# A change to a kernel

A Trainium2 kernel in raw Bass for eight cores. Each change is traced through the code before it is run; then its result is given, and at the end why.

## The inputs

From the reference program:

~~~python
D_MODEL = 2048
BATCH = 8
SEQ = 2048
DEPTH = 1
RET_HEADS = 4
RET_HEAD_DIM = 256
RET_WIDTH = RET_HEADS * RET_HEAD_DIM
RET_CHUNK = 128
RET_ROPE_THETA = 10000.0
MOBA_HEADS = 8
MOBA_HEAD_DIM = 128
MOBA_WIDTH = MOBA_HEADS * MOBA_HEAD_DIM
MOBA_BLOCK = 256
MOBA_TOPK = 3
MOBA_Q_CHUNK = 64
ROPE_THETA = 500000.0
ROT_DIM = MOBA_HEAD_DIM // 4
D_FF = 5632
CONV_WIDTH = 3
EPS = 1e-6
IN_SIZES = (RET_WIDTH, RET_WIDTH, RET_WIDTH, RET_WIDTH,
            MOBA_WIDTH, MOBA_WIDTH, MOBA_WIDTH,
            D_MODEL, D_MODEL)
IN_TOTAL = sum(IN_SIZES)
def setup_inputs(seed: int = 0) -> dict:
    key = jax.random.key(seed)
    ks = jax.random.split(key, 14)
    f32 = jnp.float32
    def normal(k, shape, scale):
        return jax.random.normal(k, shape, f32) * scale
    def gain(k, shape):
        return 1.0 + 0.05 * jax.random.normal(k, shape, f32)
    return {
        "x": jax.random.normal(ks[0], (BATCH, SEQ, D_MODEL), f32),
        "attn_norm_w": gain(ks[1], (DEPTH, D_MODEL)),
        "w_in": normal(ks[2], (DEPTH, D_MODEL, IN_TOTAL), D_MODEL ** -0.5),
        "ret_norm_w": gain(ks[3], (DEPTH, RET_WIDTH)),
        "w_ret_up": normal(ks[4], (DEPTH, RET_WIDTH, D_MODEL), RET_WIDTH ** -0.5),
        "w_moba_up": normal(ks[5], (DEPTH, MOBA_WIDTH, D_MODEL), MOBA_WIDTH ** -0.5),
        "w_out": normal(ks[6], (DEPTH, D_MODEL, D_MODEL), D_MODEL ** -0.5),
        "ffn_norm_w": gain(ks[7], (DEPTH, D_MODEL)),
        "w_ffn_up": normal(ks[8], (DEPTH, D_MODEL, 2 * D_FF), D_MODEL ** -0.5),
        "conv_w": normal(ks[9], (DEPTH, CONV_WIDTH, 2 * D_FF), CONV_WIDTH ** -0.5),
        "conv_b": normal(ks[10], (DEPTH, 2 * D_FF), 0.01),
        "w_ffn_down": normal(ks[11], (DEPTH, D_FF, D_MODEL), D_FF ** -0.5),
        "final_norm_w": gain(ks[12], (D_MODEL,)),
    }
~~~

## The kernel

This version passes the check below. Parts that the changes do not touch are left out, as marked.

~~~python
import math
from contextlib import ExitStack
import numpy as np
import ml_dtypes
import concourse.bass as bass
import concourse.mybir as mybir
from concourse.bass_utils import run_bass_kernel_spmd
F32 = mybir.dt.float32
BF16 = mybir.dt.bfloat16
AF = mybir.ActivationFunctionType
ALU = mybir.AluOpType
AX = mybir.AxisListType
S = 2048
D = 2048
NT = 16
KC = 16
# ... lines 17 to 32 left out
    def mark(self, *event):
        self.n += self.step
        self.counts[event] = self.n
        return self.sem, self.step
    def also(self, *event):
        self.counts[event] = self.n
    def at(self, *event):
        return self.sem, (self.counts[event] if self.final else 1)
class Kern:
    pass
def _consts():
    c = {}
    bf = ml_dtypes.bfloat16
    c["c_ident"] = np.eye(128, dtype=np.float32).astype(bf)
    c["c_ones"] = np.ones((128, 128), np.float32).astype(bf)
    c["c_cm"] = np.where(np.arange(128)[None, :] <= np.arange(128)[:, None], 0.0, -1e30).astype(bf)
    pos = np.arange(S, dtype=np.float64)
    inv = 500000.0 ** (-np.arange(0, 32, 2, dtype=np.float64) / 32.0)
    ang = (pos[None, :].astype(np.float32) * inv[:, None].astype(np.float32)).astype(np.float32).astype(np.float64)
    c["c_mcos"] = np.concatenate([np.cos(ang)] * 4, 0).astype(np.float32)
    c["c_msin"] = np.concatenate([-np.sin(ang), np.sin(ang)] * 2, 0).astype(np.float32)
    pastneg = np.zeros((128, 16, 8), np.float32)
    past01 = np.zeros((128, 16, 8), np.float32)
    ownneg = np.full((128, 16, 8), -1e30, np.float32)
# ... lines 57 to 68 left out
    inv_r = 10000.0 ** (-np.arange(0, 256, 2, dtype=np.float64) / 256.0)
    ang_r = (pos[None, :].astype(np.float32) * inv_r[:, None].astype(np.float32)).astype(np.float32).astype(np.float64)
    c["c_rcos"] = np.cos(ang_r).astype(np.float32)
    c["c_rsin"] = np.sin(ang_r).astype(np.float32)
    rdt = np.zeros((128, 4, 128), np.float64)
    rzeta = np.zeros((128, 4), np.float64)
    repsq = np.zeros((128, 4, 512), np.float64)
    kk_ = np.arange(128, dtype=np.float64)
    gch = np.zeros((4,), np.float64)
    for h in range(4):
        lg = np.log1p(-np.exp2(-5.0 - h))
        causal = (kk_[:, None] <= kk_[None, :])
        rdt[:, h, :] = np.where(causal, np.exp(-lg * (kk_[:, None] + 1.0)) / 16.0, 0.0)
        rzeta[:, h] = np.exp(lg * (127.0 - kk_)) / 16.0
        eq = EPS / np.exp(2.0 * lg * (kk_ + 1.0))
        repsq[:, h, :] = np.tile(eq, 4)[None, :]
        gch[h] = np.exp(lg * 128.0)
    c["c_rdt"] = rdt.astype(np.float32)
    c["c_rzeta"] = rzeta.astype(np.float32)
    c["c_repsq"] = repsq.astype(np.float32)
# ... lines 89 to 99 left out
def lay(nc, k, base, specs):
    for name, shape, dtype in specs:
        k.tile[name] = nc.alloc_sbuf_tensor_at(name, list(shape), dtype, offset=base)
# ... lines 103 to 107 left out
def place_tiles(nc, k):
    k.tile = {}
    r = lay(nc, k, 16512, [("ident", [128, 128], BF16), ("ones", [128, 128], BF16), ("epst", [128, 1], F32)])
    a = lay(nc, k, r, ring("wring", NW, [128, KC, 128], BF16))
    h = lay(nc, k, a, [("hT", [128, KC, S], BF16)])
    f = lay(nc, k, h, [("m_cos", [64, S], F32), ("m_sin", [64, S], F32), ("m_cm", [128, 128], BF16),
                       ("m_pastneg", [128, 128], F32), ("m_past01", [128, 128], F32), ("m_ownneg", [128, 128], F32)]
            + ring("m_R", 2, [64, S], F32) + [("m_P", [64, S], F32)] + ring("m_qT", 2, [128, S], BF16)
# ... lines 116 to 118 left out
    lay(nc, k, f, [("m_qT2", [128, S], BF16), ("m_kT2", [128, S], BF16), ("m_vtok2", [128, NT, 130], BF16)]
        + ring("m_E", 2, [128, S], BF16) + ring("m_ET", 3, [128, 1024], BF16) + ring("m_oq", 2, [128, NT, 128], BF16)
        + ring("m_oout", 2, [128, S], BF16) + [
        ("m_s1", [128, 128], F32), ("m_cmp", [128, 1024], BF16), ("m_rank", [128, 128], F32)]
        + ring("m_selb", 2, [128, 128], F32) + ring("m_bm", 2, [128, 8], F32) + ring("m_max", 2, [128, 1], F32)
        + ring("m_bias", 2, [128, 8], F32) + [("m_seen", [128, 8], F32), ("m_km32", [128, 8], F32)]
        + ring("m_kmb", 2, [128, 8], BF16) + ring("m_rec", 2, [128, 3], F32))
# ... lines 126 to 135 left out
    m = lay(nc, k, w, [("o_wout0", [128, KC, 512], BF16), ("o_wout1", [128, KC, 512], BF16)])
    lay(nc, k, m, [("o_mgt0", [128, 14 * 128], BF16), ("o_mgt1", [128, 14 * 128], BF16)])
    lay(nc, k, a, [("h2T", [128, KC, S], BF16)])
    lay(nc, k, h, [("o_wout2", [128, KC, 512], BF16), ("o_wout3", [128, KC, 512], BF16)]
# ... lines 140 to 154 left out
    k.psum_full = one("psum_full")
    k.act_out = one("act_out")
    k.dve_out = one("dve_out")
# ... lines 158 to 177 left out
def weight_plan(k):
    d = k.dram
    plan = []
    for h in range(8):
        for what, off in (("mq", OFF_MQ), ("mk", OFF_MK), ("mv", OFF_MV)):
            plan.append(((what, h), d["w_in"], off // 128 + h, KC))
    for h in range(4):
        for what, off in (("rq", OFF_RQ), ("rk", OFF_RK), ("rv", OFF_RV), ("rg", OFF_RG)):
            for c in range(2):
                plan.append(((what, h, c), d["w_in"], off // 128 + h * 2 + c, KC))
    for c in range(KC):
        plan.append((("gr", c), d["w_in"], OFF_GR // 128 + c, KC))
        plan.append((("gm", c), d["w_in"], OFF_GM // 128 + c, KC))
        plan.append((("ru", c), d["w_ret_up"], c, 8))
        plan.append((("mu", c), d["w_moba_up"], c, 8))
    for c in range(NFF):
        plan.append((("fa", c), d["w_ffn_up"], c, KC))
        plan.append((("fb", c), d["w_ffn_up"], NFF + c, KC))
    k.w_plan = plan
# ... lines 197 to 210 stand in the diff
UNIT_AT = {u: n for n, u in enumerate(START_UNITS + [u for own in HEAD_UNITS for u in own])}
UNIT_OF = {n: u for u, n in UNIT_AT.items()}
# ... lines 213 to 236 stand in the diff
FILL_AT = bank_fills()
E_FILL = {x: n for n, x in enumerate(x for x in FILL_AT if x[0] == "E")}
def o_fill(s):
# ... lines 240 to 252 stand in the diff
    i = k.w_index[key]
    pe.wait_ge(*k.w_in[i % NW].at(*key))
    return k.tile[f"wring{i % NW}"]
def pe_norm_tile(pe, k, t):
    xn = k.tile[f"p_xn{t % 2}"]
    pe.wait_ge(*k.dve_out.at("p_xn", t))
    for half in range(2):
        bank = 2 + 2 * (t % 2) + half
        pv = k.ps[bank][:].bitcast(BF16)
        if t >= 2:
            pe.wait_ge(*(k.dve_out if half else k.act_out).at("p_hT", t - 2, half))
        for c8 in range(8):
            c = half * 8 + c8
            mm = pe.transpose(pv[:, c8 * 128:(c8 + 1) * 128], xn[:, c * 128:(c + 1) * 128], k.tile["ident"][:])
        mm.then_inc(*k.psum_full.mark("p_tr", t, half))
def pe_norm(pe, k):
    pe.wait_ge(*k.const_in.at("ident"))
    done = 0
    for s in range(20):
        if s < NT:
            pe_norm_tile(pe, k, s)
        while done < 24 and 2 * done < 3 * (s - 3):
            what, h, j = START_UNITS[done]
# ... lines 276 to 286 stand in the diff
        mm = pe.matmul(k.ps[bank][:, :], wt[:, kc, :], acts[:, kc, j * 512:(j + 1) * 512],
                       start=(kc == 0), stop=(kc == nk - 1))
    return mm
def pe_unit(pe, k, unit, part):
    what, h, j = unit
    T, n = k.tile, UNIT_AT[unit]
# ... lines 293 to 320 stand in the diff
    bank = 2 + n % 4
    lo, hi = 512 * c, min(512 * (c + 1), 128 * (t + 1))
    if n >= 4:
        pe.wait_ge(*k.act_out.at("m_exp", n - 4))
    else:
        pe.wait_ge(*k.act_out.at("p_hT", NT - 1, 0))
        pe.wait_ge(*k.dve_out.at("p_hT", NT - 1, 1))
    if t == 0:
        pe.wait_ge(*k.dve_out.at("m_rot", h))
    last = c == t // 4
    mm = pe.matmul(k.ps[bank][:, 0:hi - lo], T[f"m_qT{h % 3}"][:, t * 128:(t + 1) * 128], T[f"m_kT{h % 3}"][:, lo:hi],
                   start=True, stop=not last)
    if last:
        mm = pe.matmul(k.ps[bank][:, hi - lo - 128:hi - lo], T["ident"][:], T["m_cm"][:], start=False, stop=True)
    mm.then_inc(*k.psum_full.mark("m_S", n))
def pe_moba_t(pe, k, g, f):
    t, e = g % NT, FILL_AT["E", g, f]
# ... lines 338 to 345 stand in the diff
    mm.then_inc(*k.psum_full.mark("m_T", e))
def pe_moba_pv(pe, k, g, f):
    T, h, t = k.tile, g // NT, g % NT
    pe.wait_ge(*k.act_out.at("m_et", FILL_AT["E", g, f]))
    if f == 0:
        if t == 0:
            pe.wait_ge(*k.act_out.at("mv", h, 3))
            pe.wait_ge(*k.dve_out.at("m_vone"))
        if t % 3 == 0 and g > 0:
            pe.wait_ge(*k.dve_out.at("m_oq", g - 1))
    ef = E_FILL["E", g, f]
    o = k.ps[7][:, t % 3 * 129:t % 3 * 129 + 129]
    for i in range(8 * f, min(8 * f + 8, t + 1)):
        mm = pe.matmul(o, T[f"m_ET{ef % 3}"][:, i % 8 * 128:(i % 8 + 1) * 128], T[f"m_vtok{h % 3}"][:, i, 0:129],
                       start=(i == 0), stop=(i == t))
    mm.then_inc(*k.psum_full.mark("m_PV", ef))
    if f == t // 8:
        k.psum_full.also("m_O", g)
def pe_moba_otr(pe, k, h, half):
# ... lines 365 to 397 stand in the diff
def pe_ret_pair(pe, k, h, what, before):
    w0, w1 = pe_weights(pe, k, what, h, 0), pe_weights(pe, k, what, h, 1)
    for j in range(4):
        base = 2 * (j % 2)
        if j >= 2:
            pe.wait_ge(*(k.dve_out if what in ("rq", "rk") else k.act_out).at(what, h, j - 2))
        elif before is not None:
            pe.wait_ge(*(k.dve_out if before in ("rq", "rk") else k.act_out).at(before, h, j + 2))
        elif h >= 1:
            pe.wait_ge(*k.dve_out.at("r_or", h - 1, 3))
        pe_project(pe, k, w0, base, j, k.tile["hT"])
        pe_project(pe, k, w1, base + 1, j, k.tile["hT"]).then_inc(*k.psum_full.mark(what, h, j))
    k.psum_full.also("used", what, h, 0)
    k.psum_full.also("used", what, h, 1)
def pe_ret_tok(pe, k, h):
    T = k.tile
    for what, src in (("r_kTok", "r_kT"), ("r_vtok", "r_vT")):
        for g in range(4):
# ... lines 416 to 422 left out
            for t4 in range(4):
                for c in range(2):
                    n = t4 * 2 + c
                    t = g * 4 + t4
                    mm = pe.transpose(pv[:, n * 128:(n + 1) * 128], T[src][:, c, t * 128:(t + 1) * 128], T["ident"][:])
            mm.then_inc(*k.psum_full.mark(what, h, g))
def pe_ret_a(pe, k, h, n):
    T, st = k.tile, n % 2
# ... lines 431 to 435 left out
    for c in range(2):
        mm = pe.matmul(k.ps[st][:, 0:128], T["r_kT"][:, c, cs], T["r_qT"][:, c, cs], start=(c == 0), stop=(c == 1))
    mm.then_inc(*k.psum_full.mark("r_S", h, n))
    if n < NT - 1:
        if n >= 2:
            pe.wait_ge(*k.dve_out.at("r_W", h, n - 2))
        for c in range(2):
            mm = pe.matmul(k.ps[2 + st][:, c * 256:(c + 1) * 256], T["r_kTok"][:, n, c * 128:(c + 1) * 128],
                           T["r_vtok"][:, n, :], start=True, stop=True)
        mm.then_inc(*k.psum_full.mark("r_KV", h, n))
def pe_ret_b(pe, k, h, n):
    T, st = k.tile, n % 2
# ... lines 448 to 451 left out
    elif h >= 1:
# ... lines 453 to 455 left out
    for ec in range(2):
        reg = k.ps[4 + st][:, ec * 128:(ec + 1) * 128]
        mm = pe.matmul(reg, T["r_vtok"][:, n, ec * 128:(ec + 1) * 128], T[f"r_PT{st}"][:], start=True, stop=(n == 0))
        if n > 0:
            for c in range(2):
                mm = pe.matmul(reg, T[f"r_Wb{st}"][:, c * 256 + ec * 128:c * 256 + (ec + 1) * 128], T["r_qT"][:, c, cs],
                               start=False, stop=(c == 1))
    mm.then_inc(*k.psum_full.mark("r_O", h, n))
def pe_ret(pe, k):
    T = k.tile
    pe.wait_ge(*k.act_out.at("end", "moba"))
    pe.wait_ge(*k.dve_out.at("end", "moba"))
    for h in range(4):
# ... lines 469 to 479 left out
        for j in range(4):
# ... lines 481 to 484 left out
            for c in range(2):
                mm = pe.matmul(k.ps[j][:, :], T["ones"][:], T["r_vT"][:, c, sl], start=(c == 0), stop=(c == 1))
            mm.then_inc(*k.psum_full.mark("r_ssq", h, j))
    k.psum_full.also("end", "ret")
def pe_merge(pe, k):
    T = k.tile
# ... lines 491 to 495 left out
    for c in range(KC):
        ws = [pe_weights(pe, k, what, c) for what in ("gr", "gm", "ru", "mu")]
        for j in range(4):
# ... lines 499 to 502 left out
            gate = pe_project(pe, k, ws[0], base, j, T["hT"])
            if j == 3:
                gate.then_inc(*k.psum_full.mark("used", "gr", c))
            pe_project(pe, k, ws[1], base + 1, j, T["hT"]).then_inc(*k.psum_full.mark("g_gate", it))
# ... lines 507 to 517 left out
def pe_out_tr(pe, k, t):
    T = k.tile
    pe.wait_ge(*k.dve_out.at("o_xn", t))
    for half in range(2):
        bank = 4 + 2 * (t % 2) + half
        pv = k.ps[bank][:].bitcast(BF16)
        if t >= 2:
            pe.wait_ge(*k.act_out.at("o_h2T", t - 2, half))
        for c8 in range(8):
            c = half * 8 + c8
            mm = pe.transpose(pv[:, c8 * 128:(c8 + 1) * 128], T["o_xn"][:, c * 128:(c + 1) * 128], T["ident"][:])
        mm.then_inc(*k.psum_full.mark("o_tr", t, half))
def pe_out(pe, k):
    T = k.tile
    pe.wait_ge(*k.act_out.at("end", "merge"))
    for n, (t, cg) in enumerate(OUT_ORDER):
        bank = n % 4
        if n < 4:
            pe.wait_ge(*k.dve_out.at("g_tt", 4 * KC - 2))
# ... lines 537 to 540 left out
        if n == 0:
            pe.wait_ge(*k.dve_out.at("g_mg", 4 * (KC - 1) - 1))
        for kc in range(KC):
            if kc < 14:
                lhsT = T[f"o_mgt{t % 3}"][:, kc * 128:(kc + 1) * 128]
            else:
                lhsT = T[f"g_mgc{kc % 2}"][:, t * 128:(t + 1) * 128]
            if n == 0 and kc == 15:
                pe.wait_ge(*k.dve_out.at("end", "merge"))
            mm = pe.matmul(k.ps[bank][:, :], lhsT, T[f"o_wout{cg}"][:, kc, :], start=(kc == 0), stop=(kc == KC - 1))
        mm.then_inc(*k.psum_full.mark("o_mm", t, cg))
        if (t, cg) == (2, 3):
            pe_out_tr(pe, k, 0)
        elif t == 3 and cg == 1:
            pe_out_tr(pe, k, 1)
        elif t == 3 and cg == 3:
            pe_out_tr(pe, k, 2)
        elif t >= 4 and cg == 2:
            pe_out_tr(pe, k, t - 1)
    k.psum_full.also("end", "out")
def pe_ffn_up(pe, k):
    T = k.tile
    for c in range(NFF):
        wa, wb = pe_weights(pe, k, "fa", c), pe_weights(pe, k, "fb", c)
        for j in range(4):
            for ab, wt in enumerate((wa, wb)):
# ... lines 567 to 571 left out
                elif g < 4:
# ... lines 573 to 575 left out
                pe_project(pe, k, wt, g % 8, j, T["h2T"]).then_inc(*k.psum_full.mark("f_up", g))
# ... lines 577 to 599 left out
def pe_ffn_down(pe, k):
    T = k.tile
    for n, (half, t, q) in enumerate(DOWN):
# ... lines 603 to 611 left out
        for kc in range(NH):
            mm = pe.matmul(k.ps[n % 8][:, :], gt[:, kc * 128:(kc + 1) * 128], T[f"d_wd{w}"][:, kc, :],
                           start=(kc == 0), stop=(kc == NH - 1))
        mm.then_inc(*k.psum_full.mark("d_mm", n))
# ... lines 616 to 630 left out
def norm_evict(k, t, half):
    pv = k.ps[2 + 2 * (t % 2) + half][:].bitcast(BF16)
    out = k.tile["hT"][:, half * 8:(half + 1) * 8, t * 128:(t + 1) * 128]
    return out, pv.rearrange("p (c n) -> p c n", n=128)
def act_norm(act, k):
    T = k.tile
# ... lines 637 to 641 left out
            if s >= 1:
                act.wait_ge(*k.act_out.at("p_ss", s - 1))
            if s >= 2:
                act.wait_ge(*k.psum_full.at("p_tr", s - 2, 1))
            act_rms(act, k, "p", s, T[f"p_xt{s % 4}"], T[f"p_xn{s % 2}"])
        if 1 <= s <= NT:
            out, pv = norm_evict(k, s - 1, 0)
            act.wait_ge(*k.psum_full.at("p_tr", s - 1, 0))
            act.activation(out=out, in_=pv, func=AF.Copy).then_inc(*k.act_out.mark("p_hT", s - 1, 0))
        while done < 24 and 2 * done < 3 * (s - 4):
            act_unit(act, k, START_UNITS[done])
            done += 1
    k.act_out.also("end", "norm")
    for unit in START_UNITS[done:]:
        act_unit(act, k, unit)
# ... lines 657 to 664 stand in the diff
        act.wait_ge(*k.psum_full.at("p_tr", NT - 1, 1))
    if what == "mv":
        if h >= 3 and j == 0:
            act.wait_ge(*k.psum_full.at("m_O", (h - 3) * NT + NT - 1))
        act.activation(out=T[f"m_vtok{h % 3}"][:, 4 * j:4 * j + 4, 0:128],
                       in_=ps[:, :].rearrange("p (t n) -> p t n", n=128), func=AF.Copy).then_inc(*k.act_out.mark(*unit))
    else:
        if h >= 3 and j == 0:
            act.wait_ge(*k.psum_full.at("m_S", CHUNK[(h - 2) * NT] - 1))
        act.activation(out=T[f"m_{what[1]}T{h % 3}"][:, j * 512:(j + 1) * 512], in_=ps[:, :], func=AF.Copy).then_inc(
# ... lines 675 to 681 stand in the diff
    act.wait_ge(*k.dve_out.at("m_bias", g))
    if g >= 2:
        act.wait_ge(*k.psum_full.at("m_T", FILL_AT["E", g - 2, (g - 2) % NT // 8]))
    for n in range(t // 2 + 1):
        c = n // 2
        bank = k.ps[2 + (CHUNK[g] + c) % 4]
        lo, hi = 256 * n, min(256 * (n + 1), 128 * (t + 1))
        a = act.activation(out=k.tile[f"m_E{g % 2}"][:, lo:hi], in_=bank[:, lo - 512 * c:hi - 512 * c], func=AF.Exp,
                           bias=k.tile[f"m_bias{g % 2}"][:, n:n + 1], scale=SCALE)
        if n % 2 == 1 or n == t // 2:
            a.then_inc(*k.act_out.mark("m_exp", CHUNK[g] + c))
def act_moba_et(act, k, g, f):
    e, ef = FILL_AT["E", g, f], E_FILL["E", g, f]
    width = (min(8 * f + 8, g % NT + 1) - 8 * f) * 128
    act.wait_ge(*k.psum_full.at("m_T", e))
    if ef >= 3:
        act.wait_ge(*k.psum_full.at("m_PV", ef - 3))
    act.activation(out=k.tile[f"m_ET{ef % 3}"][:, 0:width], in_=k.ps[6][:].bitcast(BF16)[:, 0:width],
                   func=AF.Copy).then_inc(*k.act_out.mark("m_et", e))
def act_moba_otr(act, k, h, half):
    e = FILL_AT["O", h, half]
    act.wait_ge(*k.psum_full.at("m_T", e))
    if half == 0 and h >= 2:
        act.wait_ge(*k.om_out[h % 2].at(h - 2))
    act.activation(out=k.tile[f"m_oout{h % 2}"][:, half * 1024:(half + 1) * 1024], in_=k.ps[6][:].bitcast(BF16),
                   func=AF.Copy).then_inc(*k.act_out.mark("m_et", e))
    k.act_out.also("m_oout", h, half)
def act_moba(act, k):
    for s in range(NG + 2):
# ... lines 711 to 721 stand in the diff
            act_moba_otr(act, k, *o_fill(s)[1:])
    k.act_out.also("end", "moba")
def act_ret(act, k):
    T = k.tile
    act.wait_ge(*k.psum_full.at("end", "moba"))
    act.wait_ge(*k.dve_out.at("end", "moba"))
    act.wait_ge(*k.om_out[0].at("end"))
    act.wait_ge(*k.om_out[1].at("end"))
    act.wait_ge(*k.const_in.at("ret"))
    for h in range(4):
        for what, dst, func in (("rv", "r_vT", AF.Copy), ("rg", "r_gs", AF.Silu)):
            if h >= 1 and what == "rv":
                act.wait_ge(*k.dve_out.at("r_or", h - 1, 3))
            for j in range(4):
# ... lines 736 to 759 left out
def act_merge(act, k):
    T = k.tile
# ... lines 762 to 764 left out
    for it in range(4 * KC):
# ... lines 766 to 780 left out
    T = k.tile
# ... lines 782 to 790 left out
def act_ffn_up(act, k):
    T = k.tile
    act.wait_ge(*k.psum_full.at("end", "out"))
    act.wait_ge(*k.const_in.at("ffn"))
    for c in range(NFF):
        for j in range(4):
            n = 4 * c + j
            for ab in range(2):
# ... lines 799 to 804 left out
                elif j == 0:
# ... lines 806 to 824 left out
    T = k.tile
# ... lines 826 to 843 left out
def dve_norm(dve, k):
    T = k.tile
# ... lines 846 to 854 left out
            dve_rstd(dve, k, "p", s, T[f"p_xt{s % 4}"], T["p_wbc"], T[f"p_xn{s % 2}"]).then_inc(
                *k.dve_out.mark("p_xn", s))
        if 1 <= s <= NT:
            out, pv = norm_evict(k, s - 1, 1)
            dve.wait_ge(*k.psum_full.at("p_tr", s - 1, 1))
            dve.tensor_copy(out=out, in_=pv).then_inc(*k.dve_out.mark("p_hT", s - 1, 1))
            if s == NT:
                k.dve_out.also("end", "norm")
        while done < 24 and 2 * done < 3 * (s - 4):
            dve_unit(dve, k, START_UNITS[done])
            done += 1
    for unit in START_UNITS[done:24]:
        dve_unit(dve, k, unit)
def v3(ap2d):
# ... lines 869 to 877 stand in the diff
            dve.wait_ge(*k.dve_out.at("m_rot", h - 2))
        dve.tensor_copy(out=k.tile[f"m_R{h % 2}"][lo:lo + 32, j * 512:(j + 1) * 512],
                        in_=k.ps[UNIT_AT[unit] % 2][0:32, :]).then_inc(*k.dve_out.mark("m_rr", what, h, j))
def dve_rotate(dve, k, h, part):
    T, R, P = k.tile, k.tile[f"m_R{h % 2}"], k.tile["m_P"]
    if part == 0:
        dve.wait_ge(*k.dve_out.at("m_rr", "mk", h, 3))
        dve.wait_ge(*k.swap_in.at(h))
        dve.tensor_tensor(out=R[:], in0=R[:], in1=T["m_cos"][:], op=ALU.mult).then_inc(*k.dve_out.mark("m_rcos", h))
    elif part == 1:
        dve.tensor_tensor(out=P[:], in0=P[:], in1=T["m_sin"][:], op=ALU.mult).then_inc(*k.dve_out.mark("m_rsin", h))
    elif part < 4:
        lo = 32 * (part - 2)
        dve.wait_ge(*k.dve_out.at("m_rsin", h))
        dve.tensor_tensor(out=T[f"m_{'qk'[part - 2]}T{h % 3}"][0:32, :], in0=R[lo:lo + 32, :], in1=P[lo:lo + 32, :],
                          op=ALU.add).then_inc(*k.dve_out.mark("m_rot", h))
    else:
        dve.wait_ge(*k.dve_out.at("m_rot", h))
        if h >= 1:
            dve.wait_ge(*k.dve_out.at("m_kmb", h - 1))
        dve.tensor_reduce(out=T["m_km32"][:, 0:8], in_=T[f"m_kT{h % 3}"][:, :].rearrange("p (n s) -> p n s", s=256),
# ... lines 899 to 914 stand in the diff
                      in0=v3(s1[:]).unsqueeze(2).to_broadcast([128, NT, 8, 8]),
                      in1=v3(s1[:]).unsqueeze(3).to_broadcast([128, NT, 8, 8]), op=ALU.is_gt).then_inc(
        *k.dve_out.mark("m_cmp", h))
    dve.wait_ge(*k.dve_out.at("m_cmp", h))
    dve.tensor_reduce(out=v3(rank[:]), in_=cmpt[:].rearrange("p (t n m) -> p t n m", n=8, m=8), axis=AX.X,
                      op=ALU.add).then_inc(*k.dve_out.mark("m_rank", h))
    dve.wait_ge(*k.dve_out.at("m_rank", h))
    dve.scalar_tensor_tensor(out=rank[:], in0=rank[:], scalar=3.0, in1=T["m_past01"][:], op0=ALU.is_lt,
                             op1=ALU.mult).then_inc(*k.dve_out.mark("m_best", h))
    dve.wait_ge(*k.dve_out.at("m_best", h))
    if h >= 2:
        dve.wait_ge(*k.dve_out.at("m_bias", (h - 1) * NT - 1))
    dve.scalar_tensor_tensor(out=selb[:], in0=rank[:], scalar=1e30, in1=T["m_ownneg"][:], op0=ALU.mult,
                             op1=ALU.add).then_inc(*k.dve_out.mark("m_selb", h))
def dve_moba_max(dve, k, g):
    T, h, t = k.tile, g // NT, g % NT
# ... lines 931 to 935 left out
    for c in range(t // 4 + 1):
        bank = k.ps[2 + (CHUNK[g] + c) % 4]
# ... lines 938 to 940 left out
        if whole:
            dve.tensor_reduce(out=bm[:, 2 * c:2 * c + whole],
                              in_=bank[:, 0:256 * whole].rearrange("p (n s) -> p n s", s=256), axis=AX.X,
                              op=ALU.max).then_inc(*k.dve_out.mark("m_bm", g, 2 * c))
        if width % 256:
            dve.tensor_reduce(out=bm[:, 2 * c + whole:2 * c + whole + 1], in_=bank[:, 256 * whole:width], axis=AX.X,
# ... lines 947 to 953 left out
    dve.tensor_tensor(out=T["m_seen"][:, 0:nb], in0=bm[:, 0:nb], in1=selb, op=ALU.add).then_inc(
# ... lines 955 to 963 left out
def dve_moba_norm(dve, k, g):
    T, h, t = k.tile, g // NT, g % NT
# ... lines 966 to 971 left out
    dve.reciprocal(rec[:, 0:n], o[:, :, 128]).then_inc(*k.dve_out.mark("m_rec", g))
    dve.wait_ge(*k.dve_out.at("m_rec", g))
    if h >= 2 and t == 2:
        dve.wait_ge(*k.psum_full.at("m_T", FILL_AT["O", h - 2, 1]))
    dve.tensor_tensor(out=T[f"m_oq{h % 2}"][:, t + 1 - n:t + 1, :], in0=o[:, :, 0:128],
                      in1=rec[:, 0:n].unsqueeze(2).to_broadcast([128, n, 128]), op=ALU.mult).then_inc(
        *k.dve_out.mark("m_oq", g))
def dve_moba(dve, k):
    T = k.tile
    dve.wait_ge(*k.moba_in.at("all"))
    dve.wait_ge(*k.act_out.at("end", "norm"))
    dve.wait_ge(*k.psum_full.at("p_tr", NT - 1, 1))
    dve.memset(T["m_vtok2"][:, :, 128:130], 1.0).then_inc(*k.dve_out.mark("m_vone"))
    for part in range(5):
# ... lines 986 to 991 stand in the diff
        if g >= 0 and (g % NT % 3 == 2 or g % NT == 15):
            dve_moba_norm(dve, k, g)
        if s < NG:
# ... lines 995 to 1005 stand in the diff
    tm = [T[f"r_tmp{i}"] for i in range(4)]
    for j in range(4):
        sl = slice(j * 512, (j + 1) * 512)
        a, b = k.ps[2 * (j % 2)], k.ps[2 * (j % 2) + 1]
        dve.wait_ge(*k.psum_full.at(what, h, j))
        if j > 0:
            dve.wait_ge(*k.dve_out.at(what + "_rot", h, j - 1))
        elif before is not None:
            dve.wait_ge(*k.dve_out.at(*before))
        dve.tensor_tensor(out=tm[0][:], in0=a[:, :], in1=T["r_cos"][:, sl], op=ALU.mult)
        dve.tensor_tensor(out=tm[1][:], in0=b[:, :], in1=T["r_sin"][:, sl], op=ALU.mult)
        dve.tensor_tensor(out=tm[2][:], in0=b[:, :], in1=T["r_cos"][:, sl], op=ALU.mult)
        dve.tensor_tensor(out=tm[3][:], in0=a[:, :], in1=T["r_sin"][:, sl], op=ALU.mult).then_inc(
            *k.dve_out.mark(what, h, j))
        dve.wait_ge(*k.dve_out.at(what, h, j))
        dve.tensor_tensor(out=dst[:, 0, sl], in0=tm[0][:], in1=tm[1][:], op=ALU.subtract)
        dve.tensor_tensor(out=dst[:, 1, sl], in0=tm[2][:], in1=tm[3][:], op=ALU.add).then_inc(
            *k.dve_out.mark(what + "_rot", h, j))
    k.dve_out.also(what, h, 3)
def dve_ret(dve, k):
    T = k.tile
# ... lines 1027 to 1031 left out
    _, gch = _get_consts()
    for h in range(4):
# ... lines 1034 to 1042 left out
        for n in range(NT + 1):
            if n < NT:
# ... lines 1045 to 1048 left out
                elif h >= 1:
# ... lines 1050 to 1053 left out
            if 0 <= m < NT - 1:
# ... lines 1055 to 1058 left out
                elif h >= 1:
# ... lines 1060 to 1062 left out
                else:
                    dve.scalar_tensor_tensor(out=T["r_W"][:], in0=T["r_W"][:], scalar=float(gch[h]),
                                             in1=k.ps[2 + st][:, :], op0=ALU.mult, op1=ALU.add).then_inc(
                        *k.dve_out.mark("r_W", h, m))
        dve.wait_ge(*k.act_out.at("r_sq", h))
        for j in range(4):
# ... lines 1069 to 1072 left out
            dve.scalar_tensor_tensor(out=T["r_nrm"][:], in0=k.ps[j][:, :], scalar=1.0 / 256.0, in1=T["r_epsq"][:, h, :],
                                     op0=ALU.mult, op1=ALU.add).then_inc(*k.dve_out.mark("r_ms", h, j))
# ... lines 1075 to 1087 left out
def dve_merge(dve, k):
    T = k.tile
# ... lines 1090 to 1092 left out
    for c in range(KC):
        mc = T[f"g_mgc{c % 2}"]
        for j in range(4):
# ... lines 1096 to 1106 left out
            dve.tensor_tensor(out=mc[:, j * 512:(j + 1) * 512], in0=T[f"g_sg{k2}"][:], in1=T[f"g_sg{k2 + 1}"][:],
                              op=ALU.add).then_inc(*k.dve_out.mark("g_mg", it))
    k.dve_out.also("end", "merge")
def dve_out_stage(dve, k):
    T = k.tile
    for n, (t, cg) in enumerate(OUT_ORDER):
# ... lines 1113 to 1116 left out
        dve.tensor_tensor(out=xb[:, cs], in0=k.ps[n % 4][:, :], in1=xb[:, cs], op=ALU.add).then_inc(
# ... lines 1118 to 1124 left out
def dve_ffn_up(dve, k):
    T = k.tile
# ... lines 1127 to 1134 left out
    for c in range(NFF):
        for j in range(4):
            n = 4 * c + j
            for ab in range(2):
# ... lines 1139 to 1141 left out
                for tap in (1, 0):
                    if tap == 0:
                        dve.wait_ge(*k.dve_out.at("f_tap", c, j, ab, 1))
                    dve.scalar_tensor_tensor(out=y[:], in0=u[:, j * 512 + tap:j * 512 + tap + 512],
                                             scalar=T["f_convw"][:, tap * 88 + chn:tap * 88 + chn + 1], in1=y[:],
                                             op0=ALU.mult, op1=ALU.add).then_inc(
# ... lines 1148 to 1153 left out
    T, c, j = k.tile, n // 4, n % 4
# ... lines 1155 to 1160 left out
def dve_ffn_down(dve, k):
    T = k.tile
    for n, (half, t, q) in enumerate(DOWN):
# ... lines 1164 to 1168 left out
        dve.tensor_tensor(out=xr[:, cs], in0=k.ps[n % 8][:, :], in1=xr[:, cs], op=ALU.add).then_inc(
# ... lines 1170 to 1198 left out
def pool_program(pool, k):
    first_merge = 8 * 3 + 4 * 8
    n_attn = first_merge + KC * 4
# ... lines 1202 to 1222 left out
    for q in (2, 3):
        for kc in range(0, NH, 2):
            pool_wd(pool, k, 0, q, kc, kc + 2)
    for q in (0, 1):
        for kc in range(0, NH, 2):
            pool.wait_ge(*k.psum_full.at("d_mm", 10 + q * NH + kc))
            pool_wd(pool, k, 1, q, kc, kc + 2)
    for q in (2, 3):
        pool.wait_ge(*k.psum_full.at("d_mm", DOWN_LAST["w", 0, q - 2]))
        for kc in range(0, NH, 2):
            pool_wd(pool, k, 1, q, kc, kc + 2)
# ... lines 1234 to 1236 left out
def sp_norm(sp, k):
# ... lines 1238 to 1250 left out
    for tile, src in (("m_cos", d["c_mcos"]), ("m_sin", d["c_msin"]), ("m_cm", d["c_cm"]),
                      ("m_pastneg", d["c_pastneg"].rearrange(flat)), ("m_past01", d["c_past01"].rearrange(flat)),
                      ("m_ownneg", d["c_ownneg"].rearrange(flat))):
        sp.dma_start(out=k.tile[tile][:], in_=src).then_inc(*k.moba_in.mark("all"))
def sp_moba(sp, k):
    T = k.tile
    def swap(h):
        if h >= 1:
            sp.wait_ge(*k.dve_out.at("m_rot", h - 1))
        for lo, what in ((0, "mq"), (32, "mk")):
# ... lines 1261 to 1272 left out
    T, d = k.tile, k.dram
# ... lines 1274 to 1286 left out
def sp_merge(sp, k):
    T = k.tile
# ... lines 1289 to 1295 left out
    for c in range(KC - 2):
# ... lines 1297 to 1299 left out
    sp.wait_ge(*k.mg_out[0].at(KC - 4))
    sp.wait_ge(*k.mg_out[1].at(KC - 3))
def sp_out(sp, k):
    T, d = k.tile, k.dram
# ... lines 1304 to 1330 left out
    T, d = k.tile, k.dram
# ... lines 1332 to 1351 left out
    T, d = k.tile, k.dram
# ... lines 1353 to 1393 left out
def build_nc(book):
    consts, _ = _get_consts()
# ... lines 1396 to 1398 left out
    def din(name, shape, dt=F32):
        k.dram[name] = nc.dram_tensor(name, list(shape), dt, kind="ExternalInput").ap()
    din("x", [S, D])
    din("w_in", [IN_TOTAL // 128, 128, KC, 128])
    din("w_ret_up", [KC, 128, 8, 128])
    din("w_moba_up", [KC, 128, 8, 128])
    din("w_out", [4, 128, KC, 512])
    din("w_ffn_up", [2 * NFF, 128, KC, 128])
# ... lines 1407 to 1415 left out
    inputs = list(k.dram)
    k.dram["out"] = nc.dram_tensor("out", [S, D], F32, kind="ExternalOutput").ap()
    def scratch(name, shape, dt):
        return nc.dram_tensor(name, list(shape), dt, kind="Internal").ap()
    k.om = scratch("scr_om", [1024, S], BF16)
    k.oret = scratch("scr_or", [1024, S], BF16)
    k.mg = scratch("scr_mg", [NT, 128, KC * 128], BF16)
# ... lines 1423 to 1426 left out
    with ExitStack() as stack:
        k.ps = [stack.enter_context(nc.psum_tensor(f"ps{i}", [128, 512], F32)) for i in range(8)]
# ... lines 1429 to 1441 left out
def _shared_inputs(inputs):
    consts, _ = _get_consts()
    f = lambda a: np.ascontiguousarray(np.asarray(a, dtype=np.float32))
    def tiled(w, n):
        rows, cols = w.shape
        return f(np.asarray(w).reshape(rows // 128, 128, cols // n, n).transpose(2, 1, 0, 3))
    m = {
# ... lines 1449 to 1457 left out
        "retw_t": f(np.asarray(inputs["ret_norm_w"][0]).reshape(8, 128).T),
        "convw_t": f(np.asarray(inputs["conv_w"][0]).reshape(3, 88, 128).transpose(2, 0, 1).reshape(128, 264)),
        "convb_t": f(np.asarray(inputs["conv_b"][0]).reshape(88, 128).T),
# ... lines 1461 to 1463 left out
def kernel(**inputs):
    nc, names = build()
    shared = _shared_inputs(inputs)
    xs = np.asarray(inputs["x"], dtype=np.float32)
    in_maps = []
    for b in range(8):
        mm = dict(shared)
        mm["x"] = np.ascontiguousarray(xs[b])
        in_maps.append({k: mm[k] for k in names})
    res = run_bass_kernel_spmd(nc, in_maps, core_ids=list(range(8)))
    return np.stack([np.asarray(r["out"], dtype=np.float32) for r in res.results], axis=0)
~~~

## The check

Each version is built for the chip and then run in the instruction-level simulator with its race detector on. The run must end, and the outputs must be finite and agree with the reference within bounds. A version can fail by a data race, a semaphore race, a deadlock, NaN or inf, wrong values, a read of memory that it has not written, or a refusal by the build. The simulator fills memory that was never written with NaN and refuses most reads of bytes that still belong to an earlier tile. The race detector takes semaphore waits and drains, with what follows from them, as order. Queue order serves between TensorE's matmuls and transposes, except in the row-tile case below; on another engine it does not order a compute instruction's write after an earlier compute instruction's read, whatever the distance. It also counts as data races, when nothing orders them, two engines on one PSUM bank and 32-partition quadrant, reads included; two matmuls from different row tiles of one tiling mode into one bank and quadrant; and two Pool instructions in which different Q7 cores both read or both write the same 16 partitions, the cores being counted from each operand's start partition. A wait on an engine's compute instruction covers its earlier compute instructions. Most reads of SBUF or PSUM bytes last written under another tensor's name are refused, padding included.

## Change 1, to the kernel above

~~~diff
--- before.py
+++ after.py
@@ -197,14 +197,11 @@
     k.w_index = {key: i for i, (key, _, _, _) in enumerate(plan)}
 def moba_units():
     start = [(what, h, j) for j in range(4) for h in range(2) for what in ("mq", "mk", "mv")]
-    start += [("mq", 2, j) for j in range(4)] + [("bs", 0, 0)]
+    start += [("mq", 2, j) for j in range(4)]
     heads = []
     for h in range(8):
         own = [(what, h + 2, j) for what in ("mq", "mk", "mv") for j in range(4)] if h + 2 < 8 else []
-        own = own[4:] if h == 0 else own
-        if h + 1 < 8:
-            own.insert(min(3, len(own)), ("bs", h + 1, 0))
-        heads.append(own)
+        heads.append(own[4:] if h == 0 else own)
     return start, heads
 START_UNITS = moba_units()[0]
 HEAD_UNITS = moba_units()[1]
@@ -213,24 +210,30 @@
 def fill_plan():
     plan = []
     for own in HEAD_UNITS:
-        parts = [(u, p) for u in own for p in range(1 if u[0] == "bs" else 4)]
-        share = np.cumsum([1.1 + 0.22 * (t + 1) for t in range(NT) for _ in range(3)])
-        ends = [round(len(parts) * float(s / share[-1])) for s in share]
+        parts = [(u, p) for u in own for p in range(8)]
+        slots = []
+        for t in range(NT):
+            shares = [1.5 * (c <= t // 4) for c in range(4)] + [2.0, 1.5 if t > 8 or t == 0 else 0.7]
+            slots += [(1.1 + 0.22 * (t + 1)) * w / sum(shares) for w in shares]
+        share = np.cumsum(slots)
+        ends = [round(len(parts) * float(w / share[-1])) for w in share]
         begins = [0] + ends[:-1]
-        plan += [[parts[begins[3 * t + i]:ends[3 * t + i]] for i in range(3)] for t in range(NT)]
-    return plan + [[[], [], []], [[], [], []]]
+        plan += [[parts[begins[6 * t + i]:ends[6 * t + i]] for i in range(6)] for t in range(NT)]
+    return plan + [[[] for _ in range(6)] for _ in range(2)]
 FILL = fill_plan()
 NG = 8 * NT
 def first_chunks():
     return [sum(u % NT // 4 + 1 for u in range(g)) for g in range(NG + 1)]
 CHUNK = first_chunks()
 def bank_fills():
-    fills = []
+    fills = [("B", 0, 0)]
     for s in range(NG + 2):
         if 1 <= s <= NG:
             fills += [("E", s - 1, f) for f in range((s - 1) % NT // 8 + 1)]
         if s % NT == 10 and s < NG:
             fills.append(("O", s // NT, 0))
+        if s % NT == 5 and s < NG - NT:
+            fills.append(("B", s // NT + 1, 0))
         if s % NT == 1 and s > NT:
             fills.append(("O", s // NT - 1, 1))
     return {x: n for n, x in enumerate(fills)}
@@ -240,13 +243,16 @@
     if s % NT == 10 and s < NG:
         return "O", s // NT, 0
     return ("O", s // NT - 1, 1) if s % NT == 1 and s > NT else None
+def b_fill(s):
+    return s // NT + 1 if s % NT == 5 and s < NG - NT else None
+def turn_free(engine, k, e):
+    kind, h, _ = list(FILL_AT)[e - 1]
+    engine.wait_ge(*(k.dve_out.at("m_s1", h) if kind == "B" else k.act_out.at("m_et", e - 1)))
 def unit_free(engine, k, n):
     if n >= 2:
         what, h, j = UNIT_OF[n - 2]
         if what == "mv":
             engine.wait_ge(*k.act_out.at("mv", h, j))
-        elif what == "bs":
-            engine.wait_ge(*k.dve_out.at("m_s1", h))
         else:
             engine.wait_ge(*k.dve_out.at("m_rr", what, h, j))
 def pe_weights(pe, k, *key):
@@ -276,11 +282,11 @@
             if done % 6 == 0:
                 pe.wait_ge(*k.act_out.at("p_hT", 4 * j + 3, 0))
                 pe.wait_ge(*k.dve_out.at("p_hT", 4 * j + 3, 1))
-            for part in range(4):
+            for part in range(8):
                 pe_unit(pe, k, START_UNITS[done], part)
             done += 1
     for unit in START_UNITS[24:]:
-        for part in range(1 if unit[0] == "bs" else 4):
+        for part in range(8):
             pe_unit(pe, k, unit, part)
 def pe_project(pe, k, wt, bank, j, acts, nk=KC):
     for kc in range(nk):
@@ -293,28 +299,30 @@
     bank = n % 2
     if part == 0:
         unit_free(pe, k, n)
-    if what == "bs":
-        pe.wait_ge(*k.dve_out.at("m_rot", h))
-        pe.wait_ge(*k.dve_out.at("m_kmb", h))
-        for t in range(NT):
-            mm = pe.matmul(k.ps[bank][:, t * 8:(t + 1) * 8], T[f"m_qT{h % 3}"][:, t * 128:(t + 1) * 128],
-                           T[f"m_kmb{h % 2}"][:, 0:8], start=True, stop=True)
-        mm.then_inc(*k.psum_full.mark(*unit))
-        return
     wt = pe_weights(pe, k, what, h)
     if what == "mv":
-        t = 4 * j + part
-        for kc in range(KC):
-            mm = pe.matmul(k.ps[bank][:, part * 128:(part + 1) * 128], T["hT"][:, kc, t * 128:(t + 1) * 128], wt[:, kc, :],
+        t = 4 * j + part // 2
+        for kc in range(part % 2 * 8, part % 2 * 8 + 8):
+            mm = pe.matmul(k.ps[bank][:, part // 2 * 128:(part // 2 + 1) * 128], T["hT"][:, kc, t * 128:(t + 1) * 128], wt[:, kc, :],
                            start=(kc == 0), stop=(kc == KC - 1))
     else:
-        for kc in range(4 * part, 4 * part + 4):
+        for kc in range(2 * part, 2 * part + 2):
             mm = pe.matmul(k.ps[bank][:, :], wt[:, kc, :], T["hT"][:, kc, j * 512:(j + 1) * 512],
                            start=(kc == 0), stop=(kc == KC - 1))
-    if part == 3:
+    if part == 7:
         mm.then_inc(*k.psum_full.mark(*unit))
         if j == 3:
             k.psum_full.also("used", what, h)
+def pe_moba_b(pe, k, h):
+    e = FILL_AT["B", h, 0]
+    pe.wait_ge(*k.dve_out.at("m_rot", h))
+    pe.wait_ge(*k.dve_out.at("m_kmb", h))
+    if e >= 1:
+        turn_free(pe, k, e)
+    for t in range(NT):
+        mm = pe.matmul(k.ps[6][:, t * 8:(t + 1) * 8], k.tile[f"m_qT{h % 3}"][:, t * 128:(t + 1) * 128],
+                       k.tile[f"m_kmb{h % 2}"][:, 0:8], start=True, stop=True)
+    mm.then_inc(*k.psum_full.mark("m_B", h))
 def pe_moba_s(pe, k, g, c):
     T, h, t = k.tile, g // NT, g % NT
     n = CHUNK[g] + c
@@ -338,8 +346,7 @@
     hi = min(8 * f + 8, t + 1)
     pv = k.ps[6][:].bitcast(BF16)
     pe.wait_ge(*k.act_out.at("m_exp", CHUNK[g] + (hi - 1) // 4))
-    if e >= 1:
-        pe.wait_ge(*k.act_out.at("m_et", e - 1))
+    turn_free(pe, k, e)
     for i in range(8 * f, hi):
         mm = pe.transpose(pv[:, i % 8 * 128:(i % 8 + 1) * 128], k.tile[f"m_E{g % 2}"][:, i * 128:(i + 1) * 128],
                           k.tile["ident"][:])
@@ -365,33 +372,35 @@
     e = FILL_AT["O", h, half]
     pv = k.ps[6][:].bitcast(BF16)
     pe.wait_ge(*k.dve_out.at("m_oq", h * NT + (15 if half else 8)))
-    pe.wait_ge(*k.act_out.at("m_et", e - 1))
+    turn_free(pe, k, e)
     for t8 in range(8):
         mm = pe.transpose(pv[:, t8 * 128:(t8 + 1) * 128], k.tile[f"m_oq{h % 2}"][:, half * 8 + t8, :], k.tile["ident"][:])
     mm.then_inc(*k.psum_full.mark("m_T", e))
 def pe_moba(pe, k):
     pe.wait_ge(*k.moba_in.at("all"))
+    pe_moba_b(pe, k, 0)
     for s in range(NG + 2):
         chunks = CHUNK[s + 1] - CHUNK[s] if s < NG else 0
         fills = (s - 1) % NT // 8 + 1 if 1 <= s <= NG else 0
-        for c in range(min(chunks, 2)):
-            pe_moba_s(pe, k, s, c)
+        for c in range(4):
+            if c < chunks:
+                pe_moba_s(pe, k, s, c)
+            for unit, part in FILL[s][c]:
+                pe_unit(pe, k, unit, part)
         if fills:
             pe_moba_t(pe, k, s - 1, 0)
-        for unit, part in FILL[s][0]:
+        for unit, part in FILL[s][4]:
             pe_unit(pe, k, unit, part)
-        for c in range(2, chunks):
-            pe_moba_s(pe, k, s, c)
         if fills:
             pe_moba_pv(pe, k, s - 1, 0)
         if fills == 2:
             pe_moba_t(pe, k, s - 1, 1)
-        for unit, part in FILL[s][1]:
+        for unit, part in FILL[s][5]:
             pe_unit(pe, k, unit, part)
         if fills == 2:
             pe_moba_pv(pe, k, s - 1, 1)
-        for unit, part in FILL[s][2]:
-            pe_unit(pe, k, unit, part)
+        if b_fill(s):
+            pe_moba_b(pe, k, b_fill(s))
         if o_fill(s):
             pe_moba_otr(pe, k, *o_fill(s)[1:])
     k.psum_full.also("end", "moba")
@@ -657,8 +666,6 @@
 def act_unit(act, k, unit):
     what, h, j = unit
     T, ps = k.tile, k.ps[UNIT_AT[unit] % 2]
-    if what == "bs":
-        return
     act.wait_ge(*k.psum_full.at(*unit))
     if h == 2 and j == 0 and what == "mq":
         act.wait_ge(*k.dve_out.at("end", "norm"))
@@ -675,7 +682,7 @@
             *k.act_out.mark(*unit))
 def act_units(act, k, parts):
     for unit, part in parts:
-        if part == 3:
+        if part == 7:
             act_unit(act, k, unit)
 def act_moba_exp(act, k, g):
     t = g % NT
@@ -711,11 +718,10 @@
         fills = (s - 1) % NT // 8 + 1 if 1 <= s <= NG else 0
         if fills:
             act_moba_et(act, k, s - 1, 0)
-        act_units(act, k, FILL[s][0])
+        act_units(act, k, sum(FILL[s][0:5], []))
         if fills == 2:
             act_moba_et(act, k, s - 1, 1)
-        act_units(act, k, FILL[s][1])
-        act_units(act, k, FILL[s][2])
+        act_units(act, k, FILL[s][5])
         if s < NG:
             act_moba_exp(act, k, s)
         if o_fill(s):
@@ -869,9 +875,7 @@
     return ap2d.rearrange("p (t n) -> p t n", n=8)
 def dve_unit(dve, k, unit):
     what, h, j = unit
-    if what == "bs":
-        dve_moba_select(dve, k, h)
-    elif what != "mv":
+    if what != "mv":
         lo = 32 * (what == "mk")
         dve.wait_ge(*k.act_out.at(*unit))
         if h >= 2 and j == 0:
@@ -899,16 +903,16 @@
                           axis=AX.X, op=ALU.add).then_inc(*k.dve_out.mark("m_km32", h))
         dve.wait_ge(*k.dve_out.at("m_km32", h))
         if h >= 2:
-            dve.wait_ge(*k.psum_full.at("bs", h - 2, 0))
+            dve.wait_ge(*k.psum_full.at("m_B", h - 2))
         dve.tensor_scalar(out=T[f"m_kmb{h % 2}"][:], in0=T["m_km32"][:], scalar1=1.0 / 256.0, scalar2=None,
                           op0=ALU.mult).then_inc(*k.dve_out.mark("m_kmb", h))
 def dve_moba_select(dve, k, h):
     T = k.tile
     s1, cmpt, rank, selb = T["m_s1"], T["m_cmp"], T["m_rank"], T[f"m_selb{h % 2}"]
-    dve.wait_ge(*k.psum_full.at("bs", h, 0))
+    dve.wait_ge(*k.psum_full.at("m_B", h))
     if h >= 1:
         dve.wait_ge(*k.dve_out.at("m_selb", h - 1))
-    dve.tensor_tensor(out=s1[:], in0=k.ps[UNIT_AT["bs", h, 0] % 2][:, 0:128], in1=T["m_pastneg"][:], op=ALU.add).then_inc(
+    dve.tensor_tensor(out=s1[:], in0=k.ps[6][:, 0:128], in1=T["m_pastneg"][:], op=ALU.add).then_inc(
         *k.dve_out.mark("m_s1", h))
     dve.wait_ge(*k.dve_out.at("m_s1", h))
     dve.tensor_tensor(out=cmpt[:].rearrange("p (t n m) -> p t n m", n=8, m=8),
@@ -986,6 +990,7 @@
         dve_rotate(dve, k, 0, part)
     for unit in START_UNITS[24:]:
         dve_unit(dve, k, unit)
+    dve_moba_select(dve, k, 0)
     parts = [(1, part) for part in range(5)]
     for s in range(NG + 2):
         g = s - 2
@@ -995,11 +1000,13 @@
             dve_moba_max(dve, k, s)
         if parts:
             dve_rotate(dve, k, *parts.pop(0))
-        for unit, part in FILL[s][0] + FILL[s][1] + FILL[s][2]:
-            if part == 3 or unit[0] == "bs":
+        for unit, part in sum(FILL[s], []):
+            if part == 7:
                 dve_unit(dve, k, unit)
                 if unit[0] == "mk" and unit[2] == 3:
                     parts += [(unit[1], part) for part in range(5)]
+        if b_fill(s):
+            dve_moba_select(dve, k, b_fill(s))
     k.dve_out.also("end", "moba")
 def dve_ret_rot(dve, k, h, what, dst, before):
     T = k.tile
~~~

### Trace

1. Hunks in order.
 - `moba_units`: the `bs` units leave. START has 28 units, head 0 has 8, heads 1 to 5 have 12, so unit banks `n % 2` are renumbered.
 - `fill_plan`: 8 parts per unit, six lists per slot.
 - `bank_fills`, `b_fill`, `turn_free`: PSUM bank 6 gains "B" turns, and `unit_free` loses its `bs` branch.
 - `pe_norm`, `pe_unit`: eight parts; `mv` is split into half contractions.
 - `pe_moba_b`: new scores writer, bank 6, event `m_B`.
 - `pe_moba_t`, `pe_moba_otr`: the wait becomes `turn_free`.
 - `pe_moba`: all score chunks now precede the transpose, with fills between them.
 - ACT: part 7 closes a unit; lists 0 to 4 are handled before the second `m_et`, list 5 after it.
 - DVE: `dve_moba_select` is called directly, reads `k.ps[6]` and waits on `m_B`.

2. Does the renumbering lose a unit? START has 24 + 4 = 28, and 28 + 8 + 5*12 = 96 = 8 heads * 3 kinds * 4. PE, ACT and DVE all take the bank from `UNIT_AT % 2`. `dve_norm` stops at 24, `dve_moba` takes `START_UNITS[24:]` (four `mq` of head 2), and `act_norm` takes the remainder. Each unit is handled once per engine.

3. Do the split contractions accumulate correctly? For `mq`, `range(2 * part, 2 * part + 2)` gives kc 0,1 at part 0, 6,7 at part 3 and 14,15 at part 7. For `mv`, part 0 runs tile 0 with kc 0..7, part 1 kc 8..15, and part 2 starts tile 1. The Trainium skill's PSUM page says a starting matmul clears the written bits of the whole bank on its quadrants. A clear by tile 1 would hurt only if tile 0 were still open, but tile 0 ended at part 1. Between parts, PE writes banks 2 to 7 only. No partial sum is lost.

4. Do the six lists cover every part? Weights sum to 16*1.1 + 0.22*136 = 47.52. The last quotient is 1, so the last end is 96 (64 for head 0). A chunk index above t // 4 has weight 0 and so an empty list. Slots NG and NG+1 receive six empty lists, and heads 6 and 7 have no parts.

5. Can PE wait for a unit's release within one slot, before ACT or DVE can reach it? ACT handles lists 0 to 4 only after `act_moba_et(s - 1, 0)`, which needs `pe_moba_t`, issued after lists 0 to 3. DVE handles units only after `dve_moba_max(s)`, which needs the slot's chunks. A cycle needs unit n-2 to end and unit n to begin in one slot: 1 + 8 + 1 = 10 parts.
 - Slot 15 runs from round(96*42.90/47.52) = 87 to 96: nine parts, finishing unit 10 of the head and all of unit 11; the next unit is in another slot.
 - Slot 14 runs from 78 to 87: nine parts, finishing unit 9 and starting unit 10, which needs unit 8, finished at part 71 in an earlier slot.
 - Slot 0 has 1.32/47.52*96, about three parts.
 No slot reaches 10, so each release belongs to an earlier slot.

6. Can the engines finish that earlier slot without PE's current one? ACT slot s-1 needs T, PV and units of PE slot s-1, and `m_bias(s-1)`. DVE slot s-1 needs, among others, `m_O(s-3)`, the chunks of s-1, ACT's units of s-1, and perhaps `m_B` of s-1. PE has issued all of these before slot s. In slot 0, unit 28 waits for `m_rr` of unit 26, which DVE performs before `dve_moba_select(dve, k, 0)`. That closes the wait graph for units.

7. Does moving chunks 2 and 3 ahead of the transpose create a cycle? `pe_moba_s` waits for `m_exp` of n-4. With at most four chunks per slot, n-4 belongs at latest to slot s-1. `act_moba_exp(s-1)` needs only `m_bias(s-1)` and the transpose of s-3. In slot s, PE's second transpose waits for `m_et` of the first, which ACT issues before its units. ACT's list-5 units come after the second `m_et`, matching PE's order. The PV wait on `m_oq(g-1)` is met at the start of DVE slot s, by `dve_moba_norm(s-2)`.

8. Are bank 6 turns ordered? The first turns are B0 = 0, E(0,0) = 1, and so on; through slot 5, E(4,0) is 5 and B1 is 6, then E(5,0) is 7. `pe_moba_b(1)` waits for `m_et` 5. DVE then reads `k.ps[6][:, 0:128]` after `m_B`, and E(5,0) waits by `turn_free` for `m_s1` of head 1 before writing. ACT reads that bank again only after `m_T` 7, so ACT and DVE never meet in the bank. A late turn: at s = 101, B7 follows E(100,0), and E(101,0) waits for `m_s1` 7. O turns fall at s % 16 of 10 and 1, B at 5, matching PE issue order. B0 needs no predecessor, as norm uses banks 2 to 5 and units use 0 and 1.

9. Might `m_s1` be blocked while PE waits for it? DVE slot 5 finishes maxima and units, then selects. `m_s1` needs `m_B` and `m_selb(h-1)`, both past. The later wait on `m_bias((h-1)*NT-1)` concerns the previous head's last slot, also past at s = (h-1)*16 + 5. PE may advance into slot 6 but DVE needs nothing from there.

10. Are the means ready for B? For head 1 the rotation parts pop at s = 0..4, so `m_kmb(1)` arrives in slot 4 and B1 is in slot 5. For a later head, the `mk` j = 3 unit ends at part 63: slot 12 covers parts up to 69, beginning at 61. Five pops at slots 13, 14, 15, 0, 1 give `m_kmb` by slot 1 of the head before its own, four slots ahead of B. Rewriting `m_kmb{h%2}` waits for `m_B(h-2)`, issued long before; for head 2 that is B0. The pairing is safe both ways.

11. Does losing `bs` drop an order on `m_qT`? The rewrite for head h waits for the last `m_S` of head h-3. B(h-3) is earlier in PE's queue, and the wait covers it; B also waited for `m_kmb(h-3)`, so DVE's read of `m_kT` is ordered transitively.

12. Are operands written and legal? B writes 16*8 = 128 fp32 columns, exactly what DVE reads, with one PSUM input and one SBUF input. Each matmul has `start=True, stop=True`. `m_s1` and `m_selb` still follow the norm-end waits. The left-out part of `sp_moba` shows no new name, and the verdict does not rest on it.

13. The riskiest new access is DVE's read of bank 6 between ACT-evacuated transposes; `turn_free` with `m_s1` closes it, and the cycle risk closes at nine parts per slot. No fault remains in the printed lines; the forecast is a pass.

Verdict before the run: it passes the check (chance of passing: 88 in 100).

### Result

The version passed the check. It also gave the right result on a Trainium2 chip.

## Why change 1 passed

A near version deadlocked:

~~~text
DeadlockException: Deadlock detected!
simulate(): machine quiescent with 5 timeline(s) still parked — deadlock:
  Core 0: DVE waits for ACT, ACT waits for PE, PE waits for DVE.
  Core 0: DVE is stuck at I-30758 (EventSemaphore, just before kernel.py:881): act_out (Sem101) is 97 and must be >= 99. ACT I-25915 (Activation, kernel.py:702) would add 1, but comes 2 instructions after I-25913, where ACT is stuck; 1806 more instructions would add to it.
[cut]
~~~

From that version to this one (the hunks that bear on the fault; 15 others are left out):

~~~diff
--- before.py
+++ after.py
@@ -198,12 +198,9 @@
 def moba_units():
     start = [(what, h, j) for j in range(4) for h in range(2) for what in ("mq", "mk", "mv")]
-    start += [("mq", 2, j) for j in range(4)] + [("bs", 0, 0)]
+    start += [("mq", 2, j) for j in range(4)]
     heads = []
     for h in range(8):
         own = [(what, h + 2, j) for what in ("mq", "mk", "mv") for j in range(4)] if h + 2 < 8 else []
-        own = own[4:] if h == 0 else own
-        if h + 1 < 8:
-            own.insert(min(3, len(own)), ("bs", h + 1, 0))
-        heads.append(own)
+        heads.append(own[4:] if h == 0 else own)
     return start, heads
 START_UNITS = moba_units()[0]
@@ -214,5 +211,5 @@
     plan = []
     for own in HEAD_UNITS:
-        parts = [(u, p) for u in own for p in range(1 if u[0] == "bs" else 8)]
+        parts = [(u, p) for u in own for p in range(8)]
         slots = []
         for t in range(NT):
@@ -298,12 +300,4 @@
     if part == 0:
         unit_free(pe, k, n)
-    if what == "bs":
-        pe.wait_ge(*k.dve_out.at("m_rot", h))
-        pe.wait_ge(*k.dve_out.at("m_kmb", h))
-        for t in range(NT):
-            mm = pe.matmul(k.ps[bank][:, t * 8:(t + 1) * 8], T[f"m_qT{h % 3}"][:, t * 128:(t + 1) * 128],
-                           T[f"m_kmb{h % 2}"][:, 0:8], start=True, stop=True)
-        mm.then_inc(*k.psum_full.mark(*unit))
-        return
     wt = pe_weights(pe, k, what, h)
     if what == "mv":
@@ -320,4 +314,14 @@
         if j == 3:
             k.psum_full.also("used", what, h)
+def pe_moba_b(pe, k, h):
+    e = FILL_AT["B", h, 0]
+    pe.wait_ge(*k.dve_out.at("m_rot", h))
+    pe.wait_ge(*k.dve_out.at("m_kmb", h))
+    if e >= 1:
+        turn_free(pe, k, e)
+    for t in range(NT):
+        mm = pe.matmul(k.ps[6][:, t * 8:(t + 1) * 8], k.tile[f"m_qT{h % 3}"][:, t * 128:(t + 1) * 128],
+                       k.tile[f"m_kmb{h % 2}"][:, 0:8], start=True, stop=True)
+    mm.then_inc(*k.psum_full.mark("m_B", h))
 def pe_moba_s(pe, k, g, c):
     T, h, t = k.tile, g // NT, g % NT
~~~

The easiest place to break was the reuse of unit banks 0 and 1 while lists 0 to 3 are issued before `pe_moba_t`. ACT copies a slot's units only after `act_moba_et(act, k, s - 1, 0)`, so before `pe_moba_t` PE must not need a unit finished in the same slot. With `parts = [(u, p) for u in own for p in range(8)]`, the end of unit n-2 and the start of unit n span 10 parts, and no slot holds more than nine.

The near version kept `bs` as a one-part unit, so that span could shrink to three parts. In head 0 the order was `mk` j = 2, `bs`, `mk` j = 3, with 65 parts. Slot 8 took indices 23 to 26: the last part of j = 2 in list 0, `bs` in list 1, the first part of j = 3 in list 2.

PE then waits for `m_rr` of j = 2, DVE for ACT's copy of it, and ACT for the transpose behind PE's wait. The message gives this triangle; the slot is likely, since only DVE's wait is named. Its 97 against 99 fits: `m_et` would make 98, the copy 99. Moving the scores into `pe_moba_b` on bank 6 removes the short unit.

The first kernel also had `bs`, but issued `pe_moba_t` before `FILL[s][0]`. The deciding rule comes from the code.

The trace in hindsight. The forecast was right. Step 5 decided it: the 10-part span against at most nine parts per slot (78 to 87 in slot 14, 87 to 96 in slot 15) is exactly what the near version lacked. Steps 7, 8 and 10 close the moved chunks, the bank 6 turns and the block means. One detail of step 10 is too wide: part 63 holds for heads 3 to 7, while the `mk` j = 3 unit of head 2 ends at part 31 of 64, in slot 10, so its means come in slot 15 and its B turn is still later. Step 6 relies partly on left-out lines of `dve_moba_norm` and `dve_moba_max`. The pass settles in the simulator the doubts about cycles and about DVE's read of bank 6; the separate chip run gave the right result.

To carry over. When fill work is moved ahead of an instruction that another engine needs before it can drain that work, count the parts between the end of one unit and the next use of its bank against the largest slot, including any unit with fewer parts than the rest.
